# Expert pass: the turn, scale and up-projection hand-off split into two halves across two PSUM banks

A Trainium2 kernel in raw Bass, reviewed for correctness before it was run.

## The reference

~~~python
import jax, jax.numpy as jnp
from jax import lax
import numpy as np
D_MODEL = 1024
BATCH = 1
SEQ = 256
DEPTH = 2
CHUNK = 64
MIX_WIDTH = D_MODEL
A_HEADS = 4
A_DK = 128
A_DV = 128
B_HEADS = 4
B_DK = 64
B_DV = 128
GLA_RANK = 16
GLA_TAU = 16.0
C_HEADS = 4
C_DK = 64
C_DV = 128
ROPE_BASE = 10000.0
D_WIDTH = 512
D_BLOCKS = 8
D_BLOCK_DIM = D_WIDTH // D_BLOCKS
D_CONV = 4
RGLRU_C = 8.0
MOE_GROUPS = 4
MOE_EXPERTS_PER_GROUP = 8
MOE_N_EXPERTS = MOE_GROUPS * MOE_EXPERTS_PER_GROUP
MOE_TOPK = 2
MOE_DFF = 512
N_EVEN = (DEPTH + 1) // 2
N_ODD = DEPTH // 2
EPS = 1e-6
EVEN_SPLITS = (A_HEADS * A_DK, A_HEADS * A_DK, A_HEADS * A_DV, A_HEADS * A_DV,
               B_HEADS * B_DK, B_HEADS * B_DK, B_HEADS * B_DV, GLA_RANK, B_HEADS * B_DV)
EVEN_IN = sum(EVEN_SPLITS)
ODD_SPLITS = (C_HEADS * C_DK, C_HEADS * C_DK, C_HEADS * C_DV, C_HEADS * C_DV, D_WIDTH, D_WIDTH)
ODD_IN = sum(ODD_SPLITS)
kernel_name = 'hybrid_hgrn2_gla_retnet_rglru_hmoe'
def rms_norm(x, w):
    xf = x.astype(jnp.float32)
    y = xf * lax.rsqrt(jnp.mean(xf * xf, axis=-1, keepdims=True) + EPS)
    return (y * w.astype(jnp.float32)).astype(x.dtype)
def split_cols(t, sizes):
    return jnp.split(t, [int(c) for c in np.cumsum(sizes)[:-1]], axis=-1)
def split_heads(t, n_heads):
    B, L, _ = t.shape
    return t.reshape(B, L, n_heads, -1).transpose(0, 2, 1, 3)
def merge_heads(t):
    B, H, L, d = t.shape
    return t.transpose(0, 2, 1, 3).reshape(B, L, H * d)
def head_norm(o, w, center):
    if center:
        o = o - jnp.mean(o, axis=-1, keepdims=True)
    o = o * lax.rsqrt(jnp.mean(o * o, axis=-1, keepdims=True) + EPS)
    H, dv = o.shape[1], o.shape[3]
    return o * w.astype(jnp.float32).reshape(1, H, 1, dv)
def rope(t, pos):
    half = t.shape[-1] // 2
    inv = ROPE_BASE ** (-jnp.arange(half, dtype=jnp.float32) / half)
    ang = pos[:, None] * inv[None, :]
    cos, sin = jnp.cos(ang), jnp.sin(ang)
    t1, t2 = t[..., :half], t[..., half:]
    return jnp.concatenate([t1 * cos - t2 * sin, t1 * sin + t2 * cos], axis=-1)
def chunked_gla(q, k, v, log_g):
    B, H, L, dk = q.shape
    dv = v.shape[-1]
    n = L // CHUNK
    def to_chunks(t):
        return jnp.moveaxis(t.astype(jnp.float32).reshape(B, H, n, CHUNK, t.shape[-1]), 2, 0)
    causal = jnp.tril(jnp.ones((CHUNK, CHUNK), dtype=bool))[:, :, None]
    def step(S, blk):
        qc, kc, vc, gc = blk
        b = jnp.cumsum(gc, axis=2)
        b_last = b[:, :, -1:, :]
        o_inter = jnp.einsum('bhtd,bhdv->bhtv', qc * jnp.exp(b), S)
        rel = jnp.where(causal, b[:, :, :, None, :] - b[:, :, None, :, :], -jnp.inf)
        scores = jnp.einsum('bhtd,bhsd,bhtsd->bhts', qc, kc, jnp.exp(rel))
        o_intra = jnp.einsum('bhts,bhsv->bhtv', scores, vc)
        S = jnp.exp(b_last)[:, :, 0, :, None] * S + jnp.einsum(
            'bhsd,bhsv->bhdv', kc * jnp.exp(b_last - b), vc)
        return S, o_inter + o_intra
    S0 = jnp.zeros((B, H, dk, dv), jnp.float32)
    _, o = lax.scan(step, S0, (to_chunks(q), to_chunks(k), to_chunks(v), to_chunks(log_g)))
    return jnp.moveaxis(o, 0, 2).reshape(B, H, L, dv)
def even_mixer(h, w_in, lb, gla_w_up, gla_b_up, hgrn_norm_w, gla_norm_w, w_out):
    proj = (h @ w_in).astype(jnp.float32)
    a_q, a_f, a_i, a_g, b_q, b_k, b_v, b_low, b_r = split_cols(proj, EVEN_SPLITS)
    f = lb + (1.0 - lb) * jax.nn.sigmoid(a_f)
    o_a = chunked_gla(split_heads(a_q, A_HEADS), split_heads(1.0 - f, A_HEADS),
                      split_heads(a_i, A_HEADS), split_heads(jnp.log(f), A_HEADS))
    y_a = merge_heads(head_norm(o_a, hgrn_norm_w, False)) * jax.nn.silu(a_g)
    z = b_low @ gla_w_up + gla_b_up
    log_alpha = jax.nn.log_sigmoid(z) / GLA_TAU
    o_b = chunked_gla(split_heads(b_q * B_DK ** -0.5, B_HEADS), split_heads(b_k, B_HEADS),
                      split_heads(b_v, B_HEADS), split_heads(log_alpha, B_HEADS))
    y_b = merge_heads(head_norm(o_b, gla_norm_w, False)) * jax.nn.silu(b_r)
    y = jnp.concatenate([y_a, y_b], axis=-1).astype(h.dtype)
    return y @ w_out
def odd_mixer(h, w_in, ret_norm_w, conv_w, conv_b, w_r, b_r, w_i, b_i, lam, w_out):
    B, L, _ = h.shape
    proj = (h @ w_in).astype(jnp.float32)
    c_q, c_k, c_v, c_g, d_x, d_gate = split_cols(proj, ODD_SPLITS)
    pos = jnp.arange(L, dtype=jnp.float32)
    q = rope(split_heads(c_q, C_HEADS), pos)
    k = rope(split_heads(c_k, C_HEADS), pos) * C_DK ** -0.5
    log_gamma = jnp.log1p(-jnp.exp2(-5.0 - jnp.arange(C_HEADS, dtype=jnp.float32)))
    log_g = jnp.broadcast_to(log_gamma[None, :, None, None], (B, C_HEADS, L, C_DK))
    o_c = chunked_gla(q, k, split_heads(c_v, C_HEADS), log_g)
    y_c = merge_heads(head_norm(o_c, ret_norm_w, True)) * jax.nn.silu(c_g)
    xp = jnp.pad(d_x, ((0, 0), (D_CONV - 1, 0), (0, 0)))
    xc = conv_b
    for j in range(D_CONV):
        xc = xc + xp[:, j:j + L, :] * conv_w[j]
    xb = xc.reshape(B, L, D_BLOCKS, D_BLOCK_DIM)
    r = jax.nn.sigmoid(jnp.einsum('blnd,nde->blne', xb, w_r).reshape(B, L, D_WIDTH) + b_r)
    i = jax.nn.sigmoid(jnp.einsum('blnd,nde->blne', xb, w_i).reshape(B, L, D_WIDTH) + b_i)
    log_a = -RGLRU_C * r * jax.nn.softplus(-lam)
    a = jnp.exp(log_a)
    u = jnp.sqrt(-jnp.expm1(2.0 * log_a)) * (i * xc)
    def combine(left, right):
        a1, b1 = left
        a2, b2 = right
        return a1 * a2, a2 * b1 + b2
    _, hs = lax.associative_scan(combine, (a, u), axis=1)
    y_d = hs * jax.nn.gelu(d_gate)
    y = jnp.concatenate([y_c, y_d], axis=-1).astype(h.dtype)
    return y @ w_out
def hier_moe(h, w_group, b_group, w_expert, b_expert, w1, w3, w2):
    B, L, D = h.shape
    xt = h.reshape(B * L, D)
    g_logits = (xt @ w_group).astype(jnp.float32) + b_group
    g_prob = jax.nn.softmax(g_logits, axis=-1)
    g_idx = jnp.argmax(g_logits, axis=-1)
    g_w = jnp.take_along_axis(g_prob, g_idx[:, None], axis=-1)
    e_logits = ((xt @ w_expert).astype(jnp.float32) + b_expert).reshape(-1, MOE_GROUPS, MOE_EXPERTS_PER_GROUP)
    e_sel = jnp.take_along_axis(e_logits, g_idx[:, None, None], axis=1)[:, 0]
    top_v, top_i = lax.top_k(e_sel, MOE_TOPK)
    top_w = jax.nn.softmax(top_v, axis=-1)
    e_gate = jnp.sum(jax.nn.one_hot(top_i, MOE_EXPERTS_PER_GROUP) * top_w[..., None], axis=1)
    gate = (jax.nn.one_hot(g_idx, MOE_GROUPS)[:, :, None] * e_gate[:, None, :]
            * g_w[:, :, None]).reshape(-1, MOE_N_EXPERTS)
    def expert_step(acc, p):
        w1e, w3e, w2e, ge = p
        hid = jax.nn.silu(xt @ w1e) * (xt @ w3e)
        return acc + ge[:, None].astype(xt.dtype) * (hid @ w2e), None
    out, _ = lax.scan(expert_step, jnp.zeros_like(xt), (w1, w3, w2, gate.T))
    return out.reshape(B, L, D)
def setup_inputs(seed: int = 0) -> dict:
    key = jax.random.key(seed)
    ks = jax.random.split(key, 32)
    f32 = jnp.float32
    def nrm(k, shape, scale):
        return jax.random.normal(k, shape, f32) * scale
    def gain(k, shape):
        return 1.0 + 0.02 * jax.random.normal(k, shape, f32)
    u = jax.random.uniform(ks[18], (N_ODD, D_WIDTH), f32, minval=0.9, maxval=0.999)
    s = u ** (1.0 / RGLRU_C)
    return {
        'x': nrm(ks[0], (BATCH, SEQ, D_MODEL), 1.0),
        'norm_mix': gain(ks[1], (DEPTH, D_MODEL)),
        'norm_ffn': gain(ks[2], (DEPTH, D_MODEL)),
        'norm_final': gain(ks[3], (D_MODEL,)),
        'even_w_in': nrm(ks[4], (N_EVEN, D_MODEL, EVEN_IN), D_MODEL ** -0.5),
        'hgrn_lb_logits': nrm(ks[5], (DEPTH + 1, A_HEADS * A_DK), 0.5),
        'hgrn_norm_w': gain(ks[6], (N_EVEN, A_HEADS * A_DV)),
        'gla_w_up': nrm(ks[7], (N_EVEN, GLA_RANK, B_HEADS * B_DK), GLA_RANK ** -0.5),
        'gla_b_up': nrm(ks[8], (N_EVEN, B_HEADS * B_DK), 0.02),
        'gla_norm_w': gain(ks[9], (N_EVEN, B_HEADS * B_DV)),
        'even_w_out': nrm(ks[10], (N_EVEN, MIX_WIDTH, D_MODEL), MIX_WIDTH ** -0.5),
        'odd_w_in': nrm(ks[11], (N_ODD, D_MODEL, ODD_IN), D_MODEL ** -0.5),
        'ret_norm_w': gain(ks[12], (N_ODD, C_HEADS * C_DV)),
        'conv_w': nrm(ks[13], (N_ODD, D_CONV, D_WIDTH), D_CONV ** -0.5),
        'conv_b': nrm(ks[14], (N_ODD, D_WIDTH), 0.02),
        'rglru_w_r': nrm(ks[15], (N_ODD, D_BLOCKS, D_BLOCK_DIM, D_BLOCK_DIM), D_BLOCK_DIM ** -0.5),
        'rglru_b_r': nrm(ks[16], (N_ODD, D_WIDTH), 0.02),
        'rglru_w_i': nrm(ks[17], (N_ODD, D_BLOCKS, D_BLOCK_DIM, D_BLOCK_DIM), D_BLOCK_DIM ** -0.5),
        'rglru_b_i': nrm(ks[19], (N_ODD, D_WIDTH), 0.02),
        'rglru_lambda': jnp.log(s) - jnp.log1p(-s),
        'odd_w_out': nrm(ks[20], (N_ODD, MIX_WIDTH, D_MODEL), MIX_WIDTH ** -0.5),
        'moe_w_group': nrm(ks[21], (DEPTH, D_MODEL, MOE_GROUPS), D_MODEL ** -0.5),
        'moe_b_group': nrm(ks[22], (DEPTH, MOE_GROUPS), 0.01),
        'moe_w_expert': nrm(ks[23], (DEPTH, D_MODEL, MOE_N_EXPERTS), D_MODEL ** -0.5),
        'moe_b_expert': nrm(ks[24], (DEPTH, MOE_N_EXPERTS), 0.01),
        'moe_w1': nrm(ks[25], (DEPTH, MOE_N_EXPERTS, D_MODEL, MOE_DFF), D_MODEL ** -0.5),
        'moe_w3': nrm(ks[26], (DEPTH, MOE_N_EXPERTS, D_MODEL, MOE_DFF), D_MODEL ** -0.5),
        'moe_w2': nrm(ks[27], (DEPTH, MOE_N_EXPERTS, MOE_DFF, D_MODEL), MOE_DFF ** -0.5),
    }
def reference(x, norm_mix, norm_ffn, norm_final, even_w_in, hgrn_lb_logits, hgrn_norm_w,
              gla_w_up, gla_b_up, gla_norm_w, even_w_out, odd_w_in, ret_norm_w, conv_w, conv_b,
              rglru_w_r, rglru_b_r, rglru_w_i, rglru_b_i, rglru_lambda, odd_w_out,
              moe_w_group, moe_b_group, moe_w_expert, moe_b_expert, moe_w1, moe_w3, moe_w2):
    lb_table = jnp.cumsum(jax.nn.softmax(hgrn_lb_logits.astype(jnp.float32), axis=0), axis=0)
    for l in range(DEPTH):
        j = l // 2
        hn = rms_norm(x, norm_mix[l])
        if l % 2 == 0:
            mix = even_mixer(hn, even_w_in[j], lb_table[l], gla_w_up[j], gla_b_up[j],
                             hgrn_norm_w[j], gla_norm_w[j], even_w_out[j])
        else:
            mix = odd_mixer(hn, odd_w_in[j], ret_norm_w[j], conv_w[j], conv_b[j],
                            rglru_w_r[j], rglru_b_r[j], rglru_w_i[j], rglru_b_i[j],
                            rglru_lambda[j], odd_w_out[j])
        x = x + mix
        x = x + hier_moe(rms_norm(x, norm_ffn[l]), moe_w_group[l], moe_b_group[l],
                         moe_w_expert[l], moe_b_expert[l], moe_w1[l], moe_w3[l], moe_w2[l])
    return rms_norm(x, norm_final)
_drawn_inputs = setup_inputs
def setup_inputs(seed=0):
    import zlib
    import numpy as np
    out = dict(_drawn_inputs(seed))
    spreads = {}
    factors = {'norm_final': 9.001,
     'gla_b_up': 7.286,
     'ret_norm_w': 4.059,
     'rglru_b_r': 53.472,
     'rglru_b_i': 35.578,
     'moe_b_group': 2.748}
    for name, (base, spread) in spreads.items():
        noise = np.random.default_rng([zlib.crc32(name.encode()), seed]).standard_normal(out[name].shape)
        drawn = base * np.exp(spread * noise) if base else spread * noise
        out[name] = __import__('jax').numpy.asarray(drawn.astype(out[name].dtype))
    for name, factor in factors.items():
        out[name] = (out[name] * factor).astype(out[name].dtype)
    return out
~~~

## The kernel before

This version passed the check below.

Parts that the change does not touch are left out, as marked.

~~~python
from contextlib import ExitStack
import numpy as np
import concourse.bass as bass
from concourse import mybir
F32 = mybir.dt.float32
F32R = mybir.dt.float32r
I32 = mybir.dt.int32
U8 = mybir.dt.uint8
BF16 = mybir.dt.bfloat16
ACT = mybir.ActivationFunctionType
ALU = mybir.AluOpType
AX = mybir.AxisListType
P = 128
T = 256
TT = T // P
D = 1024
KC = D // P
EPS = 1e-6
HEADS = 4
CONV = 4
RG_C = 8.0
NG, NE_G = 4, 8
NE = NG * NE_G
ROUTE = NG + NE
FF = 512
PASS = 32
Q = P // PASS
SLOTS = 3
SLOT = 3 * D * FF // P
PIECE = KC * 512
ORDER = (2, 0, 1)
HALF = PIECE // 2
LOW_AT = 8192
LOW = 32
FOURTH = 3
LEVELS = (64, 32, 16, 8, 4, 2, 1)
GROUPS = ((0, 0), (1, 0), (0, 1), (1, 1))
OUT_BANKS = ((0, 2, 4, 5), (4, 5, 6, 7))
TURN_BANKS = (6, 7, 1, 3)
ROUTE_BANKS = ((0, 2, 4), (0, 1, 2))
X_BANK = 4
ROW_BANK = 7
LAG = 2
UNITS = ((1, 0), (1, PIECE), (1, 2 * PIECE), (0, 0))
STEPS = tuple([(n, u, h) for n, u in order for h in range(1 if n == "b_low" else 2)] for order in (
# ... lines 46 to 48 left out
SPLIT = ("a_f", "a_q", "d_x", "even_out1", "odd_out0")
def last_step(l, name):
    return max(i for i, step in enumerate(STEPS[l], 1) if step[0] == name)
BIG1, FILLER, TAKEN = 1.0e30, 3.0e38, -3.0e38
FILLERS = 6
EVEN_COLS = {"a_q": 0, "a_f": 512, "a_i": 1024, "a_g": 1536, "b_qk": 2048, "b_v": 2560, "b_low": 3072, "b_r": 3088}
ODD_COLS = {"c_qk": 0, "c_v": 512, "c_g": 1024, "d_x": 1536, "d_gate": 2048}
SHAPE_CONSTS = {"ident": 128, "ones": 128, "row_of": 128, "col_of": KC, "before": 128, "iota": 256, "down4": 4,
                "swap": 128, "rope": 1024, "decay": 1536}
KEPT = {"ident": 128, "ones": 128, "before": 128, "iota": 256, "down4": 4}
LENT = {"swap": 128, "rope": 1024, "decay": 1536, "w_rg": 1024, "row_of": 128, "col_of": KC}
VECTORS = {"norm_mix": 16, "norm_ffn": 16, "norm_route": 16, "lb": 12, "even_w": 8, "gla_b": 2, "ret_w": 4, "conv_w": 16,
# ... lines 61 to 67 left out
def shape_constants():
# ... lines 69 to 78 left out
    for parity in range(2):
        for block in range(3):
            for pair in range(2):
                gap = p[None, :] - p[:, None] + (P if block == 2 else 0)
                decay[:, parity, block, pair] = np.where(gap >= 0, np.exp(np.maximum(gap, 0) * log_gamma[2 * pair + parity]), 0)
    parts = {"ident": np.eye(P), "row_of": (p[:, None] % (P // KC) == p[None, :] // KC),
             "col_of": (p[:, None] // (P // KC) == np.arange(KC)[None, :]), "before": (p[:, None] < p[None, :]), "ones": np.ones((P, P)),
             "swap": (p[:, None] == (p[None, :] ^ half)), "rope": rope, "decay": decay.reshape(P, -1),
             "iota": np.broadcast_to(np.arange(1, T + 1), (P, T)),
             "down4": np.broadcast_to(np.arange(NG, 0, -1), (P, NG))}
    packed = np.concatenate([np.asarray(parts[n], np.float32) for n in SHAPE_CONSTS], axis=1)
    masks = np.stack([(p[:, None] // (2 * h) == p[None, :] // (2 * h)) & (p[:, None] % (2 * h) < h) & (p[None, :] % (2 * h) >= h)
                      for h in LEVELS], axis=1)
    return np.ascontiguousarray(packed), np.ascontiguousarray(masks.astype(np.float32).reshape(P, -1))
class Staged:
    def __init__(self, sem, each):
        self.sem, self.each = sem, each
    def at(self, stage, value):
        return self.sem, self.each * stage + value
def trunk(nc, x_in, even_w_in, even_w_out, odd_w_in, odd_w_out, gla_w_up, rglru_w_r, rglru_w_i,
          moe_w1, moe_w3, moe_w2, norm_final, vectors, shape_consts, masks_in, out):
    const_at, _ = places(SHAPE_CONSTS)
    kept_at, n_kept = places(KEPT)
    lent_at, n_lent = places(LENT)
    assert n_lent <= PIECE
    vec_at, n_vec = places(VECTORS)
    with ExitStack() as ctx:
        def sb(name, shape, dt=F32):
            return ctx.enter_context(nc.sbuf_tensor(name, shape, dt))
        def sem(name):
            return ctx.enter_context(nc.semaphore(name))
        low_banks = ctx.enter_context(nc.psum_tensor("low_banks", [P, Q, 512], F32))
        sums_of_x = ctx.enter_context(nc.psum_tensor("sums_of_x", [P, Q, 512], F32))
        bank = [low_banks[:, q, :] for q in range(Q)] + [sums_of_x[:, q, :] for q in range(Q)]
        def x_half(h):
            return sums_of_x[:, 2 * h:2 * h + 2, :].rearrange("p q (a t) -> p a q t", a=TT)
        def chunk_in_bank(k):
            return bank[X_BANK + k // 2][:, k % 2 * T:k % 2 * T + T]
        weights_at = -(-nc.sbuf_base // 32) * 32
        weights = sb("weights", [P, SLOTS, SLOT])
        x_at = -(-nc.sbuf_base // 32) * 32
        x = sb("x", [P, TT, D])
        act_at = -(-nc.sbuf_base // 32) * 32
        act_T = sb("act_T", [P, KC, T])
        assert act_at - x_at == 4 * HALF
        y_at = -(-nc.sbuf_base // 32) * 32
        y_T = sb("y_T", [P, KC, T])
        consts = sb("consts", [P, n_kept])
        vecs = sb("vecs", [P, n_vec])
        masks = sb("masks", [P, len(LEVELS) * P], U8)
        tok = sb("tok", [P, TT, D])
        gates = sb("gates", [P, TT, D])
        sums = sb("sums", [P, 2])
        root = sb("root", [P, 2])
        scale = sb("scale", [P, 2])
        scale_2 = sb("scale_2", [P, 2])
        lb_e = sb("lb_e", [P, 3, 4])
        lb_t = sb("lb_t", [P, 3, 4])
        head_ss = sb("head_ss", [P, 16])
        head_r = sb("head_r", [P, 16])
        head_m = sb("head_m", [P, 8])
        lent_from = -(-nc.sbuf_base // 32) * 32
        lent = sb("lent", [P, PIECE])
        w_rg = lent[:, lent_at["w_rg"][0]:lent_at["w_rg"][0] + 1024].rearrange("p (g m c) -> p g m c", g=2, m=4)
        sp = sb("sp", [P, 8, 4])
        counts = sb("counts", [1, NE], I32)
        zeros = sb("zeros", [P, T], BF16)
        spare = sb("spare", [P, 4])
        w_cols = sb("w_cols", [P, 2 * KC])
        def const(name, a=0, b=None):
            at, w = (kept_at if name in KEPT else lent_at)[name]
            return (consts if name in KEPT else lent)[:, at + a:at + (w if b is None else b)]
        up_pairs = nc.alloc_sbuf_tensor_at("up_pairs", [P, (lent_from - weights_at) // 4 + PIECE], F32, offset=weights_at)
# ... lines 152 to 167 left out
        def vec(name, a=0, b=None):
            at, w = vec_at[name]
            return vecs[:, at + a:at + (w if b is None else b)]
        ident = const("ident")
        rests = {unit: nc.alloc_sbuf_tensor_at(f"w_lo{unit}", [P, PIECE], F32R, offset=weights_at + 4 * (UNITS[unit][0] * SLOT + UNITS[unit][1]))
                 for unit in range(len(UNITS))}
# ... lines 174 to 185 left out
        SA = work(8192, 1536)
        SB = work(9728, 1536)
# ... lines 188 to 200 left out
        DXW = T + 4
        dx = work(7168, 4 * DXW).rearrange("p (m t) -> p m t", m=4)
        o1 = 7168 + 4 * DXW
        SC = work(o1, 1536)
# ... lines 205 to 227 left out
        logits_T = kept[:, 1, 0:T]
        pick = over("gates", TT, PASS)
        spread = over("gates", TT, P)
        place = over("gates", TT, NE)
# ... lines 232 to 240 left out
        spread_T = over("gates", TT * P)
        got = over("gates", T)
        got_T = over("gates", 2, Q, PASS)
        silu = over("gates", P)
        hid = over("gates", P)
        hid_T = over("gates", Q, PASS)
        y_tok = over("gates", T)
        ident_loaded, vecs_loaded, route_w_loaded, w_up_loaded = map(sem, ("ident_loaded", "vecs_loaded", "route_w_loaded", "w_up_loaded"))
# ... lines 249 to 333 left out
        got_kept = sem("got_kept")
        got_turned = sem("got_turned")
        got_scaled = sem("got_scaled")
        spread_turned = sem("spread_turned")
        spread_kept = sem("spread_kept")
# ... lines 339 to 363 left out
        def over_experts(eng, l, expert, counts_ready, apart=FOURTH + 1, late=False):
# ... lines 365 to 369 left out
            def run(e, like, turn, tokens, read_tokens):
                def passes(body):
                    with eng.Fori(0, tokens, PASS) as base:
                        body(base, eng.snap(n, min_val=0, max_val=2 * NE * T // PASS), read_tokens)
                        eng.reg_add(n, n, 1)
                expert(e, like, turn, passes)
# ... lines 376 to 390 left out
            one(NE - 1, NE - 1, 0)
            return eng.snap(n, min_val=0, max_val=2 * NE * T // PASS)
        block = ctx.enter_context(nc.Block())
        @block.sync
        def _(sp_q):
            def x_tile(a):
                sp_q.dma_start(x[:, a, :], x_in[0, a * P:(a + 1) * P, :]).then_inc(x_loaded[a], 16)
            def piece(name, unit, w_in, cols, width=512):
# ... lines 399 to 401 left out
                if unit == 0 and name in SPLIT:
                    for half, (first, last) in enumerate(((0, 2), (2, 4), (4, KC))):
                        sp_q.dma_start(dst[:, first:last, :], src[:, first:last, :]).then_inc(half_loaded[name, half][0], 16)
                elif name in SPLIT:
# ... lines 406 to 423 left out
            def up_to(e):
                tokens = sp_q.value_load(counts[0:1, bass.ds(e, 1)], min_val=0, max_val=T)
                with sp_q.Fori(0, tokens, PASS):
                    sp_q.reg_add(passes, passes, 1)
                return sp_q.snap(passes, min_val=1, max_val=2 * NE * T // PASS)
            def load_w(l, e, src, place, loaded):
                sp_q.dma_start(at_place(place), src[l, bass.ds(e, 1)].rearrange("o (p k) f -> p (o k f)", k=KC)
# ... lines 431 to 480 left out
            def load_experts(l):
# ... lines 482 to 501 left out
                if l:
                    sp_q.dma_start(final_w, norm_final.rearrange("(o d) -> o d", o=1).to_broadcast([P, D])).then_inc(final_w_loaded, 16)
                with sp_q.Fori(0, (NE - 2 - 2 * FOURTH) // 3) as i:
                    for j in range(3):
# ... lines 506 to 526 left out
            C = EVEN_COLS
# ... lines 528 to 573 left out
            C = ODD_COLS
# ... lines 575 to 630 left out
        def _(pe):
# ... lines 632 to 726 left out
            def finish_out(l, i):
# ... lines 728 to 731 left out
                def turn(t, js=range(4)):
                    a, h = GROUPS[t]
                    pe.wait_ge(*x_added.at(l, 2 * h + 2))
                    for j in js:
                        k = 4 * h + j
                        if l == 0:
                            ins = pe.transpose(bank[TURN_BANKS[t]][:, j * P:(j + 1) * P], act_T[:, k, a * P:(a + 1) * P], ident)
                        else:
                            at = a * T + k % 2 * P
                            ins = pe.matmul(bank[X_BANK + k // 2][:, at:at + P], act_T[:, k, a * P:(a + 1) * P], ident,
                                            start=(a == 0 and k % 2 == 0), stop=True, skip_group_check=True)
                    if js[-1] == 3:
# ... lines 744 to 765 left out
                for a in range(TT):
                    for c in range(2):
                        ins = pe.matmul(turned_logits[:, a * 64:a * 64 + ROUTE], logits_T[:, a * P:(a + 1) * P],
                                        ident[:, 64 * c:64 * c + ROUTE], start=(c == 0), stop=(c == 1))
                ins.then_inc(logits_turned.sem, 1)
                if l == 1:
# ... lines 772 to 774 left out
            def zero(b):
                for half in range(2):
                    pe.matmul(bank[b][:, half * T:(half + 1) * T], zeros[:, 0:P], zeros[:, :], start=True, stop=True, skip_group_check=True)
            def keep_warm(n, b):
                for _ in range(n):
                    zero(b)
            def even_mixer():
# ... lines 782 to 871 left out
                def heads(grp):
                    for a in range(TT):
                        for h in range(HEADS):
                            blocks = [(0, 0)] if a == 0 else [(2, 0), (1, 1)]
                            for j, (b, src) in enumerate(blocks):
                                S = SAv[:, b, h, :] if grp == 0 else SBv[:, h % 2, b, h // 2, :]
# ... lines 878 to 903 left out
            def odd_mixer():
                keep_warm(6, 0)
                first_channels(1)
                pe.wait_ge(*raw_kept.at(1, 4))
# ... lines 908 to 940 left out
                pe.wait_ge(rotated, 1)
                for b, (s0, t0) in enumerate(((0, 0), (P, P), (0, P))):
                    for m in range(2):
                        for parity in range(2):
# ... lines 945 to 957 left out
                for a in range(TT):
                    for h in range(HEADS):
                        blocks = [(0, 0)] if a == 0 else [(2, 0), (1, 1)]
                        for j, (b, src) in enumerate(blocks):
                            ins = pe.matmul(bank[2 + a][:, h * P:(h + 1) * P], SCv[:, h % 2, b, h // 2, :],
                                            tok[:, src, h * P:(h + 1) * P], start=(j == 0), stop=(j == len(blocks) - 1))
# ... lines 964 to 975 left out
            def route(l):
                def begin_sums(b):
                    for k in (2 * (b - X_BANK), 2 * (b - X_BANK) + 1):
                        ins = pe.matmul(chunk_in_bank(k), ident, act_T[:, k, :], start=(k % 2 == 0), stop=True, skip_group_check=True)
                    return ins
                if l == 0:
# ... lines 982 to 984 left out
                pe.wait_ge(*chosen_set.at(l, 1))
                pe.wait_ge(consts_loaded, 16)
                pe.matmul(bank[0][:, 0:NE], const("before"), chosen[:, 0, :], start=True, stop=True)
                pe.matmul(bank[0][:, NE:2 * NE], const("before"), chosen[:, 1, :], start=True, stop=False)
                pe.matmul(bank[0][:, NE:2 * NE], const("ones"), chosen[:, 0, :], start=False, stop=True)
                pe.matmul(bank[0][:, 64:64 + NE], const("ones"), chosen[:, 0, :], start=True, stop=False)
                pe.matmul(bank[0][:, 64:64 + NE], const("ones"), chosen[:, 1, :], start=False, stop=True).then_inc(ranks_ready.sem, 1)
                if l == 0:
                    pe.wait_ge(*x_kept.at(0, 2))
                    begin_sums(6)
                    begin_sums(7).then_inc(sums_begun, 1)
            def experts(l):
                def start():
                    if l == 1:
                        pe.wait_ge(*mean_set.at(3, 1))
                        keep_warm(4, 2)
                    pe.wait_ge(*x_kept.at(l, 4))
                    pe.wait_ge(*routed.at(l, 2))
                def expert(e, like, turn, passes):
                    last, slot = like == NE - 1, ORDER[like % 3]
                    up = up_view(like)
                    down = weights[:, slot, 2 * PIECE:].rearrange("p (c d) -> p c d", c=Q)
                    all_up, all_down = up_count(l, like) + 32 * turn, down_count(l, like) + 16 * turn
                    def body(base, n, read_tokens):
                        pe.wait_ge(picked, 2 * n + 2)
                        for a in range(TT):
                            for q in range(Q):
                                ins = pe.matmul(bank[0][PASS * q:PASS * (q + 1), 0:T], pick[:, a, :], kept[:, a, q * T:(q + 1) * T],
                                                start=(a == 0), stop=(a == TT - 1), tile_position=(0, PASS * q), skip_group_check=True)
                        ins.then_inc(gathered, 1)
                        pe.wait_ge(spread_set, 2 * n + 2)
                        for a in range(TT):
                            ins = pe.transpose(bank[3][:, T + a * P:T + (a + 1) * P], spread[:, a, :], ident)
                        ins.then_inc(spread_turned, 1)
                        pe.wait_ge(got_kept, n + 1)
                        for s in range(2):
                            ins = pe.transpose(bank[1][:, s * P:(s + 1) * P], got[:, s * P:(s + 1) * P], ident)
                        ins.then_inc(got_turned, 1)
                        pe.wait_ge(got_scaled, n + 1)
                        if last:
                            keep_warm(8, 0)
                            pe.wait_ge(*up_begun.at(l, 32))
                        elif like == FOURTH:
                            pe.wait_ge(*fourth_up.at(l, 64))
                        else:
                            pe.wait_ge(up_loaded[up_slot(like)], all_up)
                        for k in range(KC):
                            if last and k == KC // 2:
                                pe.wait_ge(up_loaded[up_slot(like)], all_up)
                            for j in range(Q):
                                ins = pe.matmul(bank[2][PASS * j:PASS * (j + 1), 0:T], got_T[:, k % 2, k // 2, :],
                                                up[:, k, :, j * P:(j + 1) * P], start=(k == 0), stop=(k == KC - 1),
                                                tile_position=(0, PASS * j), skip_group_check=True)
                            if k == KC // 2 - 1:
                                ins.then_inc(up_half_done, 1)
                        ins.then_inc(up_done, 1)
                        read_tokens()
                        pe.wait_ge(spread_kept, n + 1)
                        pe.wait_ge(hid_turned, n + 1)
                        if last:
                            pe.wait_ge(*down_begun.at(l, 16))
                        else:
                            pe.wait_ge(down_loaded[slot], all_down)
                        for c in range(Q):
                            rows_of_c = fourth_down[:, c, :] if like == FOURTH and c < TT else down[:, c, :]
                            if last and c == Q // 2:
                                pe.wait_ge(down_loaded[slot], all_down)
                            for q in range(Q):
                                ins = pe.matmul(bank[3][PASS * q:PASS * (q + 1), T:2 * T], hid_T[:, c, :],
                                                rows_of_c[:, q * T:(q + 1) * T], start=(c == 0), stop=(c == Q - 1),
                                                tile_position=(0, PASS * q), skip_group_check=True)
                        ins.then_inc(down_done, 1)
                        pe.wait_ge(y_kept, n + 1)
                        for j in range(TT):
                            for q in range(Q):
                                rows = slice(PASS * q, PASS * (q + 1))
                                dst, part = bank[X_BANK + q][:, j * T:(j + 1) * T], slice(j * P, (j + 1) * P)
                                if l == 0:
                                    ins = pe.matmul(dst, y_tok[rows, part], spread_T[rows, :], start=False, stop=True,
                                                    tile_position=(PASS * q, 0), skip_group_check=True)
                                else:
                                    ins = pe.matmul(dst, spread_T[rows, part], y_tok[rows, :], start=False, stop=True,
                                                    tile_position=(PASS * q, 0), skip_group_check=True)
                        ins.then_inc(scattered, 1)
                    passes(body)
                over_experts(pe, l, expert, start, late=True)
            pe.wait_ge(pool_set, 2)
            keep_warm(10, 0)
            pe.wait_ge(ident_loaded, 32)
            turn_tokens()
            keep_warm(4, 3)
            even_mixer()
            route(0)
# ... lines 1078 to 1082 left out
        def _(act):
# ... lines 1084 to 1144 left out
            def even_mixer():
# ... lines 1146 to 1211 left out
                root_heads(0)
                for j, (dst, src) in enumerate(((SB[:, 512:768], bank[6][:, 0:256]), (SB[:, 1280:1536], bank[7][:, 0:256]))):
                    act.wait_ge(scores_ready_B, 2 * (len(LEVELS) + 1) + j + 1)
                    act.copy(dst, src).then_inc(cross_kept_B, 1)
# ... lines 1216 to 1227 left out
            def odd_mixer():
# ... lines 1229 to 1241 left out
                for pair in range(2):
                    for g, (dst, name) in enumerate(((rr, "b_r"), (ii, "b_i"))):
                        act.wait_ge(rg_ready, 2 * pair + g + 1)
                        for j in range(2):
# ... lines 1246 to 1257 left out
                act.wait_ge(*step_done.at(1, 6))
                for m, b in enumerate((6, 7, 0, 1)):
                    act.copy(dg[:, m * T:(m + 1) * T], bank[b][:, 0:T]).then_inc(dg_kept, 1)
                round_step(1, 8)
# ... lines 1262 to 1290 left out
            def experts(l):
                def expert(e, like, turn, passes):
                    def body(base, n, read_tokens):
                        act.wait_ge(gathered, n + 1)
                        act.copy(got[:, :], bank[0][:, 0:T]).then_inc(got_kept, 1)
                        act.wait_ge(spread_turned, n + 1)
                        act.copy(spread_T[:, :], bank[3][:, T:2 * T]).then_inc(spread_kept, 1)
# ... lines 1298 to 1358 left out
        def _(dve):
# ... lines 1360 to 1373 left out
            def pair_hi(l, b):
                if l == 0:
                    dve.wait_ge(turned, b + 1)
                w = w_cols[:, KC * l + 2 * b:KC * l + 2 * b + 2]
                tt(pair_of(act_hi, b), pair_in_bank(X_BANK + b), w.unsqueeze(2).to_broadcast([P, 2, T]), ALU.mult).then_inc(scaled_v.sem, 1)
            def chunk_lo(l, k):
                dve.wait_ge(*(scaled_a.at(l, k // 2 * 2 - 2) if k >= 4 else scaled_v.at(l, k // 2 + 1)))
# ... lines 1381 to 1409 left out
            def token_scale(l):
# ... lines 1411 to 1413 left out
                for a in range(TT):
                    ts(sumsq[:, a * P:(a + 1) * P], ident, scale[:, a:a + 1], None, ALU.mult).then_inc(row_scaled.sem, 1)
            def add_squares(s, b):
                dve.wait_ge(*squared.at(s, b + 1))
# ... lines 1418 to 1423 left out
            def y_scale(l, b, at_bank, w):
                dve.wait_ge(*y_turned.at(l, b + 1))
                tt(y_hi[:, 2 * b:2 * b + 2, :], bank[at_bank][:, :].rearrange("p (k t) -> p k t", k=2),
                   w[:, 2 * b:2 * b + 2].unsqueeze(2).to_broadcast([P, 2, T]), ALU.mult).then_inc(y_scaled_v.sem, 1)
                dve.wait_ge(*y_scaled_v.at(l, b // 2 + 1))
                for k in range(2 * b, 2 * b + 4):
# ... lines 1430 to 1463 left out
            def lower_bound():
                lb = vec("lb").rearrange("p (r h) -> p r h", r=3)
                link(dve.tensor_reduce(lb_e[:, 0, :], lb.rearrange("p r h -> p h r"), AX.X, ALU.max))
                tt(lb_t[:, :, :], lb, lb_e[:, 0:1, :].to_broadcast([P, 3, 4]), ALU.subtract).then_inc(lb_set, 1)
                dve.wait_ge(lb_exped, 1)
                link(dve.tensor_reduce(lb_t[:, 2, :], lb_e[:, :, :].rearrange("p r h -> p h r"), AX.X, ALU.add))
# ... lines 1470 to 1491 left out
            def even_mixer():
# ... lines 1493 to 1495 left out
                dve.wait_ge(*step_done.at(0, 2))
                tt(kA.rearrange("p (m t) -> p m t", m=4), low_banks[:, :, 0:T], row.unsqueeze(1).to_broadcast([P, 4, T]),
                   ALU.mult).then_inc(af_kept, 1)
                rest_step(0, 4)
# ... lines 1500 to 1509 left out
                def gap(i, buf, b_run, read, count, ready):
# ... lines 1511 to 1516 left out
                    if h == P:
                        ins = tt(v[:, :, 0:h], border.to_broadcast([P, n, h]), bv[:, :, 0:h], ALU.subtract)
                    else:
                        ins = tt(v, bv, border.to_broadcast([P, n, 2 * h]), ALU.subtract)
                    ins.then_inc(ready, 1)
                def decay(i, buf, k_, q_, exped, done):
# ... lines 1523 to 1537 left out
                def keep(i, dst, src, kept):
                    if i == 0:
                        tt(dst.rearrange("p (n t) -> p n t", t=P), src[:, 0:512].rearrange("p (n t) -> p n t", t=P),
                           ident.unsqueeze(1).to_broadcast([P, 4, P]), ALU.mult).then_inc(kept, 1)
                        return
                    h = LEVELS[i - 1]
                    nb, n = P // (2 * h), dst.shape[1] // P
                    mask = maskv[:, i - 1, :].rearrange("p (b c) -> p b c", c=2 * h)[:, :, h:]
                    dve.copy_predicated(dst.rearrange("p (n b c) -> p n b c", n=n, c=2 * h)[:, :, :, h:],
                                        mask.unsqueeze(1).to_broadcast([P, n, nb, h]),
                                        src[:, 0:n * 64].rearrange("p (n b c) -> p n b c", n=n, c=h)).then_inc(kept, 1)
                def keep_A(i):
# ... lines 1550 to 1567 left out
                tt(qA.rearrange("p (m t) -> p m t", m=4), qA.rearrange("p (m t) -> p m t", m=4),
                   row.unsqueeze(1).to_broadcast([P, 4, T]), ALU.mult).then_inc(aq_scaled, 1)
                dve.wait_ge(*step_done.at(0, 5))
                tt(low, bank[0][:, 0:T], row, ALU.mult).then_inc(low_kept, 1)
# ... lines 1572 to 1582 left out
                for v in (qB, kB):
                    v = v.rearrange("p (m t) -> p m t", m=2)
                    tt(v, v, row.unsqueeze(1).to_broadcast([P, 2, T]), ALU.mult).then_inc(bqk_scaled, 1)
                decay_A(2)
                dve.wait_ge(z_logged, 1)
# ... lines 1588 to 1647 left out
            def odd_mixer():
# ... lines 1649 to 1660 left out
                for pair in range(2):
                    both = slice(2 * pair, 2 * pair + 2)
                    link(tt(dx[:, both, 3:3 + T], dx[:, both, 3:3 + T], row.unsqueeze(1).to_broadcast([P, 2, T]), ALU.mult))
                    for j in range(CONV):
                        for n in range(2):
# ... lines 1666 to 1682 left out
                tmpv, rawv, rotv = (z.rearrange("p (z m t) -> p z m t", z=2, m=2) for z in (tmp, raw, rot))
                mark(tt(tmpv, rawv, tables[:, 0].unsqueeze(2).to_broadcast([P, 2, 2, T]), ALU.mult))
                rest_step(1, 6)
                dve.wait_ge(swapped, 2)
                for z in range(2):
                    mark(tt(rotv[:, z], bank[4 + z][:, :].rearrange("p (m t) -> p m t", m=2),
                            tables[:, 1, z:z + 1].to_broadcast([P, 2, T]), ALU.mult))
                dve.wait_ge(vector_step, steps[0])
                tt(rot, rot, tmp, ALU.add).then_inc(rotated, 1)
# ... lines 1692 to 1703 left out
                dgm = dg.rearrange("p (m t) -> p m t", m=4)
                tt(dgm, dgm, row.unsqueeze(1).to_broadcast([P, 4, T]), ALU.mult).then_inc(dg_scaled, 1)
                rest_step(1, 8)
                decay = const("decay").rearrange("p (q c) -> p q c", q=2)
                SCq = SC.rearrange("p (q c) -> p q c", q=2)
                for j, (q, a, b, bk) in enumerate(((0, 0, 512, 2), (1, 0, 512, 3), (0, 512, 768, 4), (1, 512, 768, 5))):
                    dve.wait_ge(ret_ready, j + 1)
                    tt(SCq[:, q, a:b], bank[bk][:, 0:b - a], decay[:, q, a:b], ALU.mult).then_inc(ret_kept, 1)
# ... lines 1712 to 1723 left out
                for a in range(TT):
# ... lines 1725 to 1729 left out
                    stt(gates[:, a, 512:1024].rearrange("p (h c) -> p h c", h=HEADS), hv, scale[:, a:a + 1],
                        mean.unsqueeze(2).to_broadcast([P, HEADS, P]), ALU.mult, ALU.subtract).then_inc(centred, 1)
                rest_step(1, 11)
                for a in range(TT):
# ... lines 1734 to 1751 left out
            def route(l):
# ... lines 1753 to 1770 left out
                link(dve.tensor_reduce(top_mark, marks, AX.X, ALU.max))
                link(tt(others, marks, top_mark.to_broadcast([P, TT, NG]), ALU.not_equal))
                for a in range(TT):
                    v = lm[:, a].rearrange("p (g e) -> p g e", g=NG)
                    mark(stt(v, others[:, a].unsqueeze(2).to_broadcast([P, NG, NE_G]), -BIG1, v, ALU.mult, ALU.add))
                dve.wait_ge(vector_step, steps[0])
                for a in range(TT):
                    mark(dve.max(r_tops[:, a, :], lm[:, a, :]))
                tt(gap, g, top_g.to_broadcast([P, TT, NG]), ALU.subtract).then_inc(group_gap.sem, 1)
                dve.wait_ge(vector_step, steps[0])
                link(dve.tensor_copy(r_pair[:, :, 0:2], r_tops[:, :, 0:2]))
                for a in range(TT):
                    mark(dve.match_replace(r_left[:, a, :], r_pair[:, a, :], row[:, a, :], TAKEN))
                tt(below, lm, r_tops[:, :, 0:1].to_broadcast([P, TT, NE]), ALU.subtract).then_inc(top_gap.sem, 1)
                dve.wait_ge(vector_step, steps[0])
                tt(chosen[:, :, :], r_left[:, :, 0:NE], lm, ALU.not_equal).then_inc(chosen_set.sem, 1)
                dve.wait_ge(*group_exped.at(l, 1))
                mark(dve.tensor_reduce(sum_g, e4, AX.X, ALU.add))
                dve.wait_ge(*top_exped.at(l, 1))
                dve.wait_ge(*chosen_set.at(l, 1))
                link(tt(below, e32, chosen[:, :, :], ALU.mult))
                link(dve.tensor_reduce(total, below, AX.X, ALU.add))
                link(tt(total, total, sum_g, ALU.mult))
                link(dve.reciprocal(total, total))
                link(tt(gate[:, :, :], below, total.to_broadcast([P, TT, NE]), ALU.mult))
                dve.wait_ge(*ranks_ready.at(l, 1))
                dve.tensor_copy(counts[0:1, :], bank[0][0:1, 64:64 + NE]).then_inc(routed.sem, 1)
                stt(place[:, :, :], bank[0][:, 0:2 * NE].rearrange("p (a e) -> p a e", a=TT), 1.0, chosen[:, :, :],
                    ALU.add, ALU.mult).then_inc(routed.sem, 1)
            def experts(l, w):
                def expert(e, like, turn, passes):
                    def body(base, n, read_tokens):
                        numbers = const("iota")[:, bass.ds(base.with_bounds(max_val=T - PASS), PASS)]
                        for a in range(TT):
                            ts(pick[:, a, :], numbers, place[:, a, bass.ds(e, 1)], scale[:, a:a + 1],
                               ALU.is_equal, ALU.mult).then_inc(picked, 1)
                        for a in range(TT):
                            ts(spread[:, a, :].rearrange("p (q s) -> p q s", q=Q), numbers.unsqueeze(1).to_broadcast([P, Q, PASS]),
                               place[:, a, bass.ds(e, 1)], gate[:, a, bass.ds(e, 1)], ALU.is_equal, ALU.mult).then_inc(spread_set, 1)
                        read_tokens()
                        dve.wait_ge(got_turned, n + 1)
                        tt(got_T[:, :, :, :], bank[1][:, 0:T].rearrange("p (s q t) -> p s q t", s=2, q=Q),
                           w.rearrange("p (q s) -> p s q", s=2).unsqueeze(3).to_broadcast([P, 2, Q, PASS]),
                           ALU.mult).then_inc(got_scaled, 1)
                        dve.wait_ge(silu_done, n + 1)
                        tt(hid[:, :], silu[:, :], bank[2][:, P:2 * P], ALU.mult).then_inc(hid_ready, 1)
                        dve.wait_ge(hid_ready, n + 1)
                        dve.transpose(hid_T[:, :, :], hid[:, :].rearrange("p (f c) -> p c f", c=Q)).then_inc(hid_turned, 1)
                    passes(body)
                total = over_experts(dve, l, expert, lambda: dve.wait_ge(*routed.at(l, 2)), late=True)
                dve.wait_ge(scattered, total)
            norm_columns()
            split_first(0)
            rest_step(0, 3)
            softplus_start()
            lower_bound()
            even_mixer()
            route(0)
            experts(0, vec("norm_ffn", 0, 8))
            dve.wait_ge(*fourth_up.at(0, 64))
            dve.wait_ge(*down_begun.at(0, 16))
            dve.wait_ge(down_loaded[ORDER[(NE - 1) % 3]], down_count(0, NE - 1))
            split_first(1)
            odd_mixer()
            route(1)
            experts(1, vec("norm_ffn", 8, 16))
            dve.wait_ge(*fourth_up.at(1, 64))
            dve.wait_ge(final_w_loaded, 16)
            for h in (1, 0):
                if h == 0:
                    dve.wait_ge(*squared.at(4, 2))
                tt(x[:, :, h * 512:(h + 1) * 512].rearrange("p a (q t) -> p a q t", q=2), x_half(h),
                   final_w[:, h * 512:(h + 1) * 512].rearrange("p (q t) -> p q t", q=2).unsqueeze(1).to_broadcast([P, TT, 2, T]),
                   ALU.mult).then_inc(weighed, 1)
            dve.wait_ge(*squared.at(4, 4))
            stt(sums[:, :], head_ss[:, 0:2], EPS, head_ss[:, 2:4], ALU.add, ALU.add).then_inc(mean_set.sem, 1)
            dve.wait_ge(*rooted.at(4, 1))
            dve.reciprocal(scale[:, :], root[:, :]).then_inc(final_scale, 1)
            dve.wait_ge(final_scale, 1)
            dve.wait_ge(weighed, 2)
            ts(tok[:, 1, :], x[:, 1, :], scale[:, 1:2], None, ALU.mult).then_inc(final_set_v, 1)
def kernel(**inputs):
# ... lines 1853 to 1883 left out
    for name, v in feeds.items():
        arrays[f"in_{name}_dram"] = v
        args.append(nc.dram_tensor(f"in_{name}_dram", v.shape, mybir.dt.from_np(v.dtype), kind="ExternalInput").ap())
    args.append(nc.dram_tensor("out_dram", (1, T, D), F32, kind="ExternalOutput").ap())
# ... lines 1888 to 1891 left out
~~~

## The change

Each expert pass turns the gathered tokens in two halves, scales them by the norm weights into `got_T`, and feeds the up projection. The change gives each half its own PSUM bank and its own semaphore step, so the vector engine can scale half 0 while the tensor engine turns half 1. The up projection can then start on the even chunks before the odd half is scaled. The chunk order becomes 0, 2, 1, 3, 4, 6, 5, 7, and the warm-up matmuls of the last expert move to bank 1.

~~~diff
--- before.py
+++ after.py
@@ -111,8 +111,10 @@
         sums_of_x = ctx.enter_context(nc.psum_tensor("sums_of_x", [P, Q, 512], F32))
         bank = [low_banks[:, q, :] for q in range(Q)] + [sums_of_x[:, q, :] for q in range(Q)]
         def x_half(h):
             return sums_of_x[:, 2 * h:2 * h + 2, :].rearrange("p q (a t) -> p a q t", a=TT)
+        def got_bank(s):
+            return bank[1][:, 0:P] if s == 0 else bank[0][:, T:T + P]
         def chunk_in_bank(k):
             return bank[X_BANK + k // 2][:, k % 2 * T:k % 2 * T + T]
         weights_at = -(-nc.sbuf_base // 32) * 32
         weights = sb("weights", [P, SLOTS, SLOT])
@@ -1017,26 +1019,27 @@
                             ins = pe.transpose(bank[3][:, T + a * P:T + (a + 1) * P], spread[:, a, :], ident)
                         ins.then_inc(spread_turned, 1)
                         pe.wait_ge(got_kept, n + 1)
                         for s in range(2):
-                            ins = pe.transpose(bank[1][:, s * P:(s + 1) * P], got[:, s * P:(s + 1) * P], ident)
-                        ins.then_inc(got_turned, 1)
-                        pe.wait_ge(got_scaled, n + 1)
+                            pe.transpose(got_bank(s), got[:, s * P:(s + 1) * P], ident).then_inc(got_turned, 1)
+                        pe.wait_ge(got_scaled, 2 * n + 1)
                         if last:
-                            keep_warm(8, 0)
+                            keep_warm(8, 1)
                             pe.wait_ge(*up_begun.at(l, 32))
                         elif like == FOURTH:
                             pe.wait_ge(*fourth_up.at(l, 64))
                         else:
                             pe.wait_ge(up_loaded[up_slot(like)], all_up)
-                        for k in range(KC):
+                        for step, k in enumerate((0, 2, 1, 3, 4, 6, 5, 7)):
+                            if step == 2:
+                                pe.wait_ge(got_scaled, 2 * n + 2)
                             if last and k == KC // 2:
                                 pe.wait_ge(up_loaded[up_slot(like)], all_up)
                             for j in range(Q):
                                 ins = pe.matmul(bank[2][PASS * j:PASS * (j + 1), 0:T], got_T[:, k % 2, k // 2, :],
                                                 up[:, k, :, j * P:(j + 1) * P], start=(k == 0), stop=(k == KC - 1),
                                                 tile_position=(0, PASS * j), skip_group_check=True)
-                            if k == KC // 2 - 1:
+                            if step == KC // 2 - 1:
                                 ins.then_inc(up_half_done, 1)
                         ins.then_inc(up_done, 1)
                         read_tokens()
                         pe.wait_ge(spread_kept, n + 1)
@@ -1807,12 +1810,13 @@
                         for a in range(TT):
                             ts(spread[:, a, :].rearrange("p (q s) -> p q s", q=Q), numbers.unsqueeze(1).to_broadcast([P, Q, PASS]),
                                place[:, a, bass.ds(e, 1)], gate[:, a, bass.ds(e, 1)], ALU.is_equal, ALU.mult).then_inc(spread_set, 1)
                         read_tokens()
-                        dve.wait_ge(got_turned, n + 1)
-                        tt(got_T[:, :, :, :], bank[1][:, 0:T].rearrange("p (s q t) -> p s q t", s=2, q=Q),
-                           w.rearrange("p (q s) -> p s q", s=2).unsqueeze(3).to_broadcast([P, 2, Q, PASS]),
-                           ALU.mult).then_inc(got_scaled, 1)
+                        for s in range(2):
+                            dve.wait_ge(got_turned, 2 * n + s + 1)
+                            tt(got_T[:, s, :, :], got_bank(s).rearrange("p (q t) -> p q t", q=Q),
+                               w.rearrange("p (q s) -> p s q", s=2)[:, s, :].unsqueeze(2).to_broadcast([P, Q, PASS]),
+                               ALU.mult).then_inc(got_scaled, 1)
                         dve.wait_ge(silu_done, n + 1)
                         tt(hid[:, :], silu[:, :], bank[2][:, P:2 * P], ALU.mult).then_inc(hid_ready, 1)
                         dve.wait_ge(hid_ready, n + 1)
                         dve.transpose(hid_T[:, :, :], hid[:, :].rearrange("p (f c) -> p c f", c=Q)).then_inc(hid_turned, 1)
~~~

## The check

The check is the build for the chip, then a run in the instruction-level simulator with its race detector on. The run must end, and the outputs must be finite and agree with the reference within bounds. The ways it can end:

A. it passes
B. a data race: two accesses to the same memory (SBUF, PSUM or DRAM) that nothing orders, a PSUM bank conflict among them
C. a semaphore race: a wait that different increments can meet, or an increment or clear that is not ordered with a wait and can change what the wait sees
D. deadlock or hang: instructions wait on each other for ever, whether the build finds the cycle, the simulator stops, or the run times out
E. NaN or inf turns up in an output or on the way
F. wrong values: finite, but they differ from the reference by more than the check allows
G. a read of memory that was never written or still holds another tile's data, or an access out of bounds
H. the build refuses the kernel: no space, an operand or instruction that the hardware rules do not allow, or a check of the builder such as low-precision accumulation
I. the chip stops the program with an error

## The review, before the run

**Bank 0, the place that deserves the least trust.** It now holds the gather result in columns 0:256 and turned half 1 in columns 256:384. The Trainium skill's PSUM page says that two engines on one bank and quadrant collide even at disjoint columns, so the whole bank must be ordered.
- ACT reads it with `act.copy(got[:, :], bank[0][:, 0:T])`. PE waits `got_kept, n + 1` before either transpose, so ACT is out before PE writes half 1.
- DVE reads half 1 after `got_turned` reaches 2n+2. From then until `got_scaled` reaches 2n+2, PE writes only bank 2 (k = 0 and 2) and, for the last expert, bank 1.
- The next gather into bank 0 follows PE's own wait for 2n+2 at `step == 2`. The same wait covers `keep_warm(6, 0)` at the start of `odd_mixer`.
- A starting transpose clears the written bits of the whole bank. The gather groups have stopped and ACT has already copied them, so nothing accumulates on those bits. The next gather starts afresh with `start=(a == 0)`.

**Bank 1.** PE writes half 0, and DVE reads it at `got_turned` 2n+1. `keep_warm(8, 1)` comes after PE's wait for `got_scaled` 2n+1, so that read is finished. Leaving the warm-up on bank 0 would have collided with the read of half 1, and it was moved. The next transpose into bank 1 follows the same wait.

**Semaphore counts.** `got_turned` rises by 2 per pass, both from PE in order. DVE waits for 2n+1 and then 2n+2. `got_scaled` rises by 2 per pass, both from DVE, and PE waits for 2n+1 and then 2n+2. For n = 0 these are 1 and 2, and for n = 1 they are 3 and 4. The form matches `picked, 2 * n + 2`, and by the bound declared for `n` (`max_val=2 * NE * T // PASS`) the value cannot exceed 1026. No shown line still waits on the old n+1 counts. The ACT lines left out could, but nothing in ACT's visible role needs these semaphores.

**`got_T`.**
- Half 1 is written while PE reads half 0, at disjoint bytes.
- DVE overwrites half 0 in pass n+1 only after `got_turned` reaches 2n+3. PE reaches that after every up matmul of pass n.
- The k order uses `k % 2` as the half. Steps 0 and 1 take k = 0 and 2, which is half 0 only. The wait for half 1 stands before k = 1.

**Up accumulation and weights.** k = 0 is still first and k = 7 still last, so `start` and `stop` are right in each quadrant. `up_half_done` fires at step 3, after k = {0, 2, 1, 3}, the same set as before. The last expert's full wait at k = 4 falls at step 4, and only k below 4 is used before it, as with the old `up_begun` cover. The reordering changes only fp32 rounding.

**Bank 2, `pick`, `spread`, `got`.** DVE's wait for 2n+2 on `got_turned` still places the next writes of `pick` and `spread` after PE's reads. The next write of `got` follows the next `gathered`. Bank 2 is reused only after `hid_turned` of the previous pass.

**Deadlock.** Both transposes are issued before PE's first wait on `got_scaled`. DVE can therefore always deliver both increments.

**Shapes.** `got_bank(s)` is [128, 128], seen as [128, 4, 32], which matches `got_T[:, s, :, :]`. The weight view is [128, 2, 4], indexed to [128, 4] and broadcast to [128, 4, 32]. Column q of half s is weight 2q+s, which matches chunk k = 2q+s. Each DVE instruction has one PSUM input. All 128 partitions and columns read are written by the transpose.

**Build.** DVE and PE each compute another wait value or two from `n`. Register pressure is the only residual worry, and it is small.

Chances: A 92%, B 2%, C 1%, D 1%, E 0.5%, F 1.5%, G 0.5%, H 1%, I 0.5%.

Forecast: A

## The result

The version passed the check.

## An earlier try

An earlier version of this change failed with a data race:

~~~text
PsumBankConflict: PSUM bank conflict (core 0): PE WRITE(low_banks) and the earlier DVE READ(low_banks) both use PSUM bank 0, partitions 0-31, and nothing orders them: the earlier instruction is DVE instruction #491 and engine PE is only synchronized with DVE instructions through #490. Two engines may not access one 2048-byte PSUM bank within the same 32-partition quadrant at the same time, reads included and whether or not their bytes overlap (here partitions 0-127 on DVE and 0-127 on PE): the bank is one single-ported RAM per partition and the hardware does not arbitrate. On trn2 the NEFF runs to completion and NRT reports TRAINIUM_NC_ERROR_TYPE_PSUM_COLLISION (NRT_EXEC_COMPLETED_WITH_ERR, code 1004), a colliding read can return corrupted data and a colliding Activation or DVE write is mostly dropped; measured for every pairing of a PE write, an Activation read or write and a DVE read or write in one block, clean across quadrants and across banks. Order the two with a semaphore wait, or put them on different banks. (neuron-cc's scheduler fences such pairs, in a pass concourse does not run; Tile serializes the accesses to each PSUM bank.)
[cut]
~~~

From that version to this one:

~~~diff
--- before.py
+++ after.py
@@ -1017,19 +1017,19 @@
                         pe.wait_ge(spread_set, 2 * n + 2)
                         for a in range(TT):
                             ins = pe.transpose(bank[3][:, T + a * P:T + (a + 1) * P], spread[:, a, :], ident)
                         ins.then_inc(spread_turned, 1)
                         pe.wait_ge(got_kept, n + 1)
                         for s in range(2):
                             pe.transpose(got_bank(s), got[:, s * P:(s + 1) * P], ident).then_inc(got_turned, 1)
                         pe.wait_ge(got_scaled, 2 * n + 1)
                         if last:
-                            keep_warm(8, 0)
+                            keep_warm(8, 1)
                             pe.wait_ge(*up_begun.at(l, 32))
                         elif like == FOURTH:
                             pe.wait_ge(*fourth_up.at(l, 64))
                         else:
                             pe.wait_ge(up_loaded[up_slot(like)], all_up)
                         for step, k in enumerate((0, 2, 1, 3, 4, 6, 5, 7)):
                             if step == 2:
                                 pe.wait_ge(got_scaled, 2 * n + 2)
                             if last and k == KC // 2:
~~~

## Which parts matter

Each of these was run through the same check:

- the change without its part at lines 1021 to 1025 (from `ins = pe.transpose(bank[1][:, s * P:(s + 1) * P], got[:, s * P:(s + 1)`) of the kernel before: deadlocked ("DeadlockException: Deadlock detected! / simulate(): machine quiescent with 44 timeline(s) still parked — deadlock: /   core 0 I-148: parked on SemWait { wait: SyncWait { sync_type: semaphore, id: 239, ant_name: Some("up_half_done"), wait_mode: sem_ge_reg, wait_value: None, wait_reg: Some("SP_SP_passes_SP_snap_145") }, receive_overhead_ns: 0 }")
- the change without its part at lines 1811 to 1814 (from `dve.wait_ge(got_turned, n + 1)`) of the kernel before: deadlocked ("DeadlockException: Deadlock detected! / simulate(): machine quiescent with 45 timeline(s) still parked — deadlock: /   core 0 I-148: parked on SemWait { wait: SyncWait { sync_type: semaphore, id: 239, ant_name: Some("up_half_done"), wait_mode: sem_ge_reg, wait_value: None, wait_reg: Some("SP_SP_passes_SP_snap_145") }, receive_overhead_ns: 0 }")

## Why

The hand-off holds because every bank that one engine reads is left alone by the others until a count says the read is over.

**Bank 0 and the warm-up.** `got_bank(1)` is `bank[0][:, T:T + P]`, so the vector engine reads bank 0 until `got_scaled` reaches 2n+2. The tensor engine's first wait is only `pe.wait_ge(got_scaled, 2 * n + 1)`, which covers half 0 in bank 1. Whatever it writes between that wait and the wait at `step == 2` must stay out of bank 0. The up matmuls of k = 0 and 2 go to bank 2, and `keep_warm(8, 1)` goes to bank 1, whose read has ended.

The earlier try decides this point. It differs by one line, `keep_warm(8, 0)`, and failed with "PE WRITE(low_banks) and the earlier DVE READ(low_banks) both use PSUM bank 0". The tensor engine was ordered after instruction #490 and not after #491. That fits a wait that covers the read of half 0 and misses the read of half 1. The two matmuls of `zero` cover all 512 columns of the bank, those of half 1 included, so a check by columns would have shown this fault too; a stray write to other columns of bank 0 was not run by itself. The version before the change could warm up on bank 0, because its only scaling step read bank 1.

**Bank 0 and the gather.** The scalar engine's `act.copy(got[:, :], bank[0][:, 0:T])` ends before either transpose, through `pe.wait_ge(got_kept, n + 1)`. The next gather follows the tensor engine's own wait for 2n+2. Dropping that second wait was not run.

**The counts.** Each semaphore now rises by two per pass, and the engine that waits on it waits for both values.
- Without the part at lines 1021 to 1025, the tensor engine raises `got_turned` once per pass. At n = 0 the vector engine passes `got_turned` ≥ 1, scales half 0 and parks on 2. In code order the tensor engine passes `got_scaled` ≥ 1, issues k = 0 and 2, and parks on `got_scaled` ≥ 2 at `step == 2`. The next increment of `got_turned` lies in the following pass, behind that wait.
- Without the part at lines 1811 to 1814, the vector engine raises `got_scaled` once per pass. The tensor engine passes 1 and parks on 2 at `step == 2`. The vector engine has gone on to `dve.wait_ge(silu_done, n + 1)`, and its next increment of `got_scaled` lies in the following pass, behind that wait. The lines that raise `silu_done` are left out; the deadlock fits their needing `up_done`, which the tensor engine raises after `step == 2`.

Both messages show the load queue parked on `up_half_done`. That increment comes at step 3, after the wait at `step == 2`, so this queue is a bystander further down the chain.

**Order of the chunks.** Steps 0 and 1 use k = 0 and 2, both with `k % 2` equal to 0, so only half 0 of `got_T` is read before the second wait. The old order would have used k = 1 before it, reading half 1 unordered; not run. `start=(k == 0)` and `stop=(k == KC - 1)` still fall on the first and last step. Step 3 is k = 3, so `up_half_done` fires after the same four chunks as before, and the old condition would fire there too.

**What is not settled.** The reports do not name the expert or pass they come from. The order of the chunks and the second wait were not taken out separately. Keeping both halves in bank 1 under the split counts was not run; by the bank rule, turning half 1 there could collide with the read of half 0.

## On a chip

The pass does not show whether the overlap saves time, since no timing is shown. For correctness, the PSUM page of the Trainium skill reports that accesses by two engines to different banks ran clean on trn2, which covers the new overlaps of banks 0, 1 and 2; this kernel itself is not shown running on a chip.

## The review in hindsight

The forecast was right. The review treated bank 0 as one unit, although the gather and the turned half lie in different columns. The deciding step was its list of what the tensor engine writes while half 1 may be read, from `got_turned` at 2n+2 until `got_scaled` at 2n+2: "PE writes only bank 2 (k = 0 and 2) and, for the last expert, bank 1."

It also stated the fault of the earlier try: "Leaving the warm-up on bank 0 would have collided with the read of half 1, and it was moved." The failed run bears this out.

The count of two increments against the waits for 2n+1 and 2n+2, on both sides, agrees with the two runs with a part left out: each halves one side's increments and deadlocks. The deadlock paragraph needed both transposes to be issued before the first wait on `got_scaled`, and the code shows that.

One line was right but could have said more. The review called the set behind `up_half_done` the same as before, but did not add that step 3 is k = 3, so that edit moves nothing.

## What to carry to other kernels

When one hand-off is split into two, list every write the producer makes from its first increment to its second wait, and check each against the bank the consumer is still reading; filler work such as warm-up matmuls counts. Judge by bank and quadrant and not by columns, as the PSUM page of the Trainium skill says. Change increments and waits on both engines together: a side left at one increment per pass deadlocked in both runs here.
